# A change to a kernel

A Trainium2 kernel in Tile for eight cores. Each change is traced through the code before it is run; then its result is given, and at the end why.

## The inputs

From the reference program:

~~~python
D_MODEL = 1024
BATCH = 1
SEQ = 256
DEPTH = 2
CTX_LEN = 256
GRID_W = 64
N_MOD = 9
D_FF = 2816
NORM_EPS = 1e-6
RWKV_HEAD = 64
D_RWKV = 3 * D_MODEL // 4
RWKV_HEADS = D_RWKV // RWKV_HEAD
DECAY_RANK = 64
ICLR_RANK = 64
GATE_RANK = 128
DECAY_SCALE = 0.606531
GN_EPS = 64e-5
D_FOURIER = D_MODEL // 4
FOURIER_GROUPS = 4
FOURIER_GROUP = D_FOURIER // FOURIER_GROUPS
D_A_IN = 3 * D_RWKV + DECAY_RANK + ICLR_RANK + GATE_RANK
D_EVEN_IN = D_A_IN + D_FOURIER
D_MIX_EVEN = D_RWKV + D_FOURIER
D_CONV = 3 * D_MODEL // 4
CONV_WIDTH = 31
POOL_WIDTHS = (2, 4, 8, 16)
D_POOL = D_MODEL // 4
POOL_GROUP = D_POOL // len(POOL_WIDTHS)
D_ODD_IN = 2 * D_CONV + D_POOL
D_MIX_ODD = D_CONV + D_POOL
kernel_name = 'hybrid_rwkv7_fnet_conformer_pool_dit'
~~~

The reference program's inputs, by name, type and shape, before any split over the cores:

~~~text
x: bfloat16 [1, 256, 1024]
c: bfloat16 [1, 1024]
ctx: bfloat16 [1, 256, 1024]
c_ctx: bfloat16 [1024]
ada_w: bfloat16 [2, 1024, 9216]
ada_b: bfloat16 [2, 9216]
norm_g: bfloat16 [2, 3, 1024]
ffn1_w_gu: bfloat16 [2, 1024, 5632]
ffn1_w_down: bfloat16 [2, 2816, 1024]
ffn2_w_gu: bfloat16 [2, 1024, 5632]
ffn2_w_down: bfloat16 [2, 2816, 1024]
e_w_in: bfloat16 [1, 1024, 2816]
e_mu: bfloat16 [1, 2560]
e_w0: bfloat16 [1, 2, 768]
e_w_up: bfloat16 [1, 2, 64, 768]
e_a0: bfloat16 [1, 2, 768]
e_a_up: bfloat16 [1, 2, 64, 768]
e_g_up: bfloat16 [1, 128, 768]
e_k_k: bfloat16 [1, 768]
e_k_a: bfloat16 [1, 768]
e_r_k: bfloat16 [1, 768]
e_gn_w: bfloat16 [1, 768]
e_gn_b: bfloat16 [1, 768]
e_w_out: bfloat16 [1, 1024, 1024]
o_w_in: bfloat16 [1, 1024, 1792]
o_conv_w: bfloat16 [1, 31, 768]
o_conv_b: bfloat16 [1, 768]
o_cnorm_g: bfloat16 [1, 768]
o_pool_w: bfloat16 [1, 4, 64, 64]
o_pool_scale: bfloat16 [1, 256]
o_w_out: bfloat16 [1, 1024, 1024]
final_g: bfloat16 [1024]
~~~

## The kernel

This version passes the check below. Parts that the changes do not touch are left out, as marked.

~~~python
import numpy as np
import ml_dtypes
import concourse.bass as bass
from concourse import mybir
AX = ("core_a", "core_b", "hbm")
G8 = [list(range(8))]
BF = mybir.dt.bfloat16
F32 = mybir.dt.float32
U16 = mybir.dt.uint16
ALU = mybir.AluOpType
ACT = mybir.ActivationFunctionType
MUL, ADD, SUB, MAX = ALU.mult, ALU.add, ALU.subtract, ALU.max
def input_shard_spec():
    return {
        "x": (None, None, AX),
        "ctx": (None, None, AX),
        "norm_g": (None, None, AX),
        "final_g": (AX,),
        "ffn1_w_down": (None, AX, None),
        "ffn2_w_down": (None, AX, None),
        "o_conv_b": (None, AX),
        "o_conv_w": (None, None, AX),
# ... lines 23 to 25 left out
def _consts():
# ... lines 27 to 30 left out
    def put(name, a):
        off[name] = sum(c.shape[1] for c in cols)
        cols.append(np.asarray(a, np.float32).reshape(128, -1))
# ... lines 34 to 57 left out
    at = 2 * np.pi * np.outer(n, n) / 256.0
    for tt in range(2):
        put("ct%d" % tt, np.cos(at)[tt * 128:(tt + 1) * 128])
        put("st%d" % tt, np.sin(at)[tt * 128:(tt + 1) * 128])
    return np.concatenate(cols, 1).astype(ml_dtypes.bfloat16), off
def _pool_table():
    out = np.zeros((4, 128, 512), np.float32)
    n = 256
    for gi, w in enumerate((2, 4, 8, 16)):
        m = np.zeros((n, n))
        for t in range(n):
            lo, hi = max(t - w // 2, 0), min(t + (w - 1 - w // 2), n - 1)
            m[lo:hi + 1, t] += 1.0 / (hi - lo + 1)
            m[t, t] -= 1.0
        out[gi] = m.reshape(2, 128, n).transpose(1, 0, 2).reshape(128, 512)
    return out.astype(ml_dtypes.bfloat16)
def _core_table():
    out = np.zeros((8, 128, 2), np.float32)
    out[:6, :, 0] = 1.0
    out[6:, :, 1] = 1.0
    return out
def kernel(tc, ins, outs):
    nc = tc.nc
    V, S, PE, GP = nc.vector, nc.scalar, nc.tensor, nc.gpsimd
# ... lines 82 to 85 left out
    with tc.tile_pool(name="sb", bufs=1) as sb, \
            tc.tile_pool(name="wk", bufs=2) as wk, \
            tc.tile_pool(name="pm", bufs=4, space=bass.MemoryType.PSUM) as pm, \
            tc.tile_pool(name="px", bufs=3, space=bass.MemoryType.PSUM) as px:
        cnt = [0]
        cur = [sb]
        GLOBAL = {"ada", "gu", "dn", "ag262", "ag132", "ag256", "a2a256", "a2a128", "snd256", "snd128", "g", "sg", "u", "act256", "act128", "rb", "dg", "sq", "bb",
                  "h0", "h1", "red", "rs", "pay262", "pay132", "hl", "gb", "xt"}
        slp = [None]
        LATE = {"gg", "bon", "b1", "bg", "gw", "fab", "sgt", "sgb", "yn", "yn2"}
        def T(shape, dt=BF, name="t"):
            cnt[0] += 1
            return cur[0].tile(shape, dt, name="%s_%d" % (name, cnt[0]))
        def W(shape, dt=BF, tag="w", bufs=2, pool=None):
            cnt[0] += 1
            if pool is not None:
                return pool.tile(shape, dt, name="%s_%d" % (tag, cnt[0]), tag=tag, bufs=bufs)
            pool = wk if tag in GLOBAL else slp[0] if tag in LATE else cur[0]
            return pool.tile(shape, dt, name="%s_%d" % (tag, cnt[0]), tag=tag, bufs=bufs)
        def MM():
            cnt[0] += 1
            return pm.tile([128, 512], F32, name="mm_%d" % cnt[0], tag="mm")
        def AU():
            cnt[0] += 1
            return px.tile([128, 512], F32, name="au_%d" % cnt[0], tag="au")
# ... lines 111 to 113 left out
        def D(out, in_, after=None):
            i = nc.sync.dma_start(out=out, in_=in_)
            for a in ([] if after is None else [after]):
                tc.add_manual_dep(i.ins, a.ins.name,
                                  mybir.DependencyInfo(mybir.DependencyClass.Sync, mybir.DependencyReason.DATA),
                                  reason="bulk load behind an exchange")
            return i
        cst = T([128, carr.shape[1]], BF, "cst")
        def C(name, n=128):
            return cst[:, coff[name]:coff[name] + n]
# ... lines 124 to 129 left out
        S.dma_start(out=c8[:, 0, :], in_=ins["c"][0, :].rearrange("(p k) -> p k", p=128))
        S.dma_start(out=c8[:, 1, :], in_=ins["c_ctx"][:].rearrange("(p k) -> p k", p=128))
        S.dma_start(out=cst[:, 0:256], in_=cdram[:, 0:256])
# ... lines 133 to 137 left out
        def warm(n, after=None):
            cnt[0] += 1
            ps = px.tile([128, 512], F32, name="wm_%d" % cnt[0], tag="Y", bufs=1)
            for _ in range(n):
                m = PE.matmul(ps[:], lhsT=zt[:], rhs=zt[:].unsqueeze(1).to_broadcast([128, 4, 128]), start=True, stop=True)
                if after is not None:
                    tc.add_manual_dep(m.ins, after.ins.name, mybir.DependencyInfo(mybir.DependencyClass.NoSync, mybir.DependencyReason.DATA),
                                      reason="issue order")
        NV = 80
# ... lines 147 to 149 left out
        def vec(eng, name, src, n=1, p0=0, p1=128, after=None):
            vcol[name] = nv[0]
            i = eng.dma_start(out=vb[p0:p1, nv[0]:nv[0] + n], in_=src, allow_slow_non_contiguous=True)
            if after is not None:
                tc.add_manual_dep(i.ins, after.ins.name,
                                  mybir.DependencyInfo(mybir.DependencyClass.Sync, mybir.DependencyReason.DATA),
                                  reason="small load behind an exchange")
            nv[0] += n
        def col(ap):
            return ap.unsqueeze(1)
        def vv(name, i=0):
            return vf[:, vcol[name] + i:vcol[name] + i + 1]
# ... lines 162 to 164 left out
        def load_ada(l, js, after=None):
            for j in js:
                ada[l, j] = W([128, 8, 128], BF, "ada", 5)
                D(ada[l, j][:], ins["ada_w"][l, :, bass.ds(j * 1024 + pid * 128, 128)].rearrange("(p k) c -> p k c", p=128), after)
# ... lines 169 to 172 left out
        S.dma_start(out=vr[0:18, :], in_=ins["ada_b"].rearrange("l (j c) -> (l j) c", c=1024)[:, bass.ds(pid_a * 128, 128)])
        S.dma_start(out=vr[18:24, :], in_=ins["norm_g"].rearrange("l n p -> (l n) p"))
        D(xt[0][:], ins["x"][0].rearrange("(q p) c -> p q c", p=128))
        def load_gu(name, l, after=None, w=None, qs=(0, 1)):
            if w is None:
                w = W([128, 8, 704], BF, "gu", 2)
            for q in qs:
                D(w[:, :, q * 352:(q + 1) * 352],
                  ins[name][l, :, bass.ds(q * 2816 + pid * 352, 352)].rearrange("(k p) c -> p k c", p=128), after)
            return w
        def load_dn(name, l, after=None):
            w = W([128, 3, 1024], BF, "dn", 2)
            D(w[:, 0:2, :], ins[name][l, 0:256, :].rearrange("(k p) c -> p k c", p=128), after)
            D(w[0:96, 2, :], ins[name][l, 256:352, :], after)
            return w
        gu0 = load_gu("ffn1_w_gu", 0)
        ow = T([128, 8, 256], BF, "ow")
        owin = ins["o_w_in"][0]
        owo = T([128, 8, 128], BF, "owo")
        pw = T([128, 128], BF, "pw")
        GP.memset(pw[:], 0.0)
        pbm = T([128, 2, 256], BF, "pbm")
        mx = tc.alloc_tile_pool(name="mx", bufs=1)
        ewp = tc.alloc_tile_pool(name="ewp", bufs=1)
        ew = ewp.tile([128, 8, 768], BF, name="ew")
        wuw = mx.tile([128, 2, 128], BF, name="wuw")
        wua = mx.tile([128, 2, 128], BF, name="wua")
        gup = mx.tile([128, 128], BF, name="gup")
        ewo = mx.tile([128, 8, 128], BF, name="ewo")
        xww = mx.tile([128, 2, 256], BF, name="xww")
        GP.memset(wuw[:], 0.0)
        GP.memset(wua[:], 0.0)
        GP.memset(xww[:], 1.0)
        ewin = ins["e_w_in"][0]
        def load_ew(i, o, after=None):
            D(ew[:, :, 128 * i:128 * (i + 1)], ewin[:, bass.ds(o, 128)].rearrange("(k p) c -> p k c", p=128), after)
        def loads_b(after):
            D(cst[:, 256:], cdram[:, 256:], after)
            load_ada(0, (4, 3), after)
            D(ew[:, :, 384:640], ewin[:, 2304:2560].rearrange("(k p) c -> p k c", p=128), after)
            load_ew(1, hc * 128 + 768, after)
            load_ew(2, hc * 128 + 1536, after)
        def loads_vec(after):
            mu0 = ins["e_mu"][0]
            Q = nc.sync
            vec(Q, "mu_r", mu0[0:2304].rearrange("(j c) -> c j", j=3)[bass.ds(hc * 128, 128), :], 3, after=after)
            vec(Q, "mu_wg", mu0[2304:2560].rearrange("(j p) -> p j", p=128), 2, after=after)
            vec(Q, "a0", ins["e_a0"][0].rearrange("d c -> c d")[bass.ds(hc * 128, 128), :], 2, after=after)
            for nm in ("e_k_k", "e_k_a", "e_r_k", "e_gn_w", "e_gn_b"):
                vec(Q, nm, col(ins[nm][0][bass.ds(hc * 128, 128)]), after=after)
            for d in range(2):
                D(wuw[0:64, d, :], ins["e_w_up"][0, d, :, bass.ds(hc * 128, 128)], after)
                D(wuw[64:65, d, :], ins["e_w0"][0, d:d + 1, bass.ds(hc * 128, 128)], after)
                D(wua[64:128, d, :], ins["e_a_up"][0, d, :, bass.ds(hc * 128, 128)], after)
        def loads_c(after):
            load_ew(0, hc * 128, after)
            D(gup[:], ins["e_g_up"][0, :, bass.ds(hc * 128, 128)], after)
            load_ew(5, 2560 + (pid % 2) * 128, after)
            D(cm[:], mdram[bass.ds(pid, 1), :, :].rearrange("o p c -> p (o c)"), after)
            Q = nc.sync
            vec(Q, "final_g", col(ins["final_g"][:]), after=after)
            vec(Q, "cb", col(ins["o_conv_b"][0]), 1, 0, 96, after=after)
            vec(Q, "cg", col(ins["o_cnorm_g"][0]), 1, 0, 96, after=after)
            vec(Q, "ps", col(ins["o_pool_scale"][0]), 1, 96, 128, after=after)
            vec(Q, "cw", ins["o_conv_w"][0].rearrange("w c -> c w"), 31, 0, 96, after=after)
        cm = T([128, 2], F32, "cm")
        hm = T([128, 2], F32, "hm")
        nhalf = T([128, 4], F32, "nhalf")
        GP.memset(nhalf[:], -0.5)
        csil = T([128, 8, 2], BF, "csil")
        S.activation(csil[:].rearrange("p k s -> p s k"), c8[:], ACT.Silu)
        mod = T([128, 2, 9, 2], F32, "mod")
        gsc = T([128, 2, 3, 2], F32, "gsc")
        gate = T([128, 2, 3, 2], F32, "gate")
        def order(inst, after):
            tc.add_manual_dep(inst.ins, after.ins.name,
                              mybir.DependencyInfo(mybir.DependencyClass.NoSync, mybir.DependencyReason.DATA),
                              reason="issue order")
        def do_mod(l, j, after=None, vafter=None):
            ps = AU()
            for k in range(8):
                m = PE.matmul(ps[:, 0:2], lhsT=ada[l, j][:, k, :], rhs=csil[:, k, :], start=(k == 0), stop=(k == 7))
                if after is not None:
                    order(m, after)
            i = V.tensor_scalar(mod[:, l, j, :], ps[:, 0:2], vv("ab%d" % l, j), None, op0=ADD)
            if vafter is not None:
                order(i, vafter)
            if j % 3 == 1:
                V.tensor_scalar(gsc[:, l, j // 3, :], mod[:, l, j, :], 1.0, vv("ng", 3 * l + j // 3), op0=ADD, op1=MUL)
            if j % 3 == 2:
                V.tensor_scalar(gate[:, l, j // 3, :], mod[:, l, j, :], 0.5 if j != 5 else 1.0, None, op0=MUL)
        ps = AU()
        PE.matmul(ps[:, 0:24], lhsT=vr[:], rhs=cst[0:24, coff["ident"]:coff["ident"] + 24], start=True, stop=True)
        V.tensor_copy(vf[:, 0:24], ps[:, 0:24])
        do_mod(0, 1)
        do_mod(0, 0)
        h = [None, None]
        for s in (1, 0):
            ps = AU()
            for q in range(2):
                PE.matmul(ps[:, q * 128:(q + 1) * 128], lhsT=xt[s][:, q, :], rhs=C("ident"), start=True, stop=True)
            h[s] = W([128, 256], F32, "h%d" % s, 3 - s)
            V.tensor_copy(h[s][:], ps[:, 0:256])
        NT = {0: 256, 1: 256, 2: 128, 3: 128}
        hcur = {}
        pays = {}
        def hv(s):
            return hcur[s] if s > 0 else h[0][:]
        def stats(src, dst, np_=128, eps=1024e-6 / 8, bias=0.0):
            sq = W([128, 256], BF, "sq")
            nt = src.shape[-1]
            if np_ < 128:
                V.memset(sq[:], 0.0)
            S.activation(sq[0:np_, 0:nt], src, ACT.Square, bias=bias)
            ps = AU()
            nq = nt // 128
            for q in range(nq):
                PE.matmul(ps[:, q:q + 1], lhsT=sq[:, q * 128:(q + 1) * 128], rhs=C("ones", 1), start=True, stop=True)
            return V.tensor_scalar(dst, ps[:, 0:nq], eps, None, op0=ADD)
        def allgather(pay, w, stream):
            if w == 256:
                ag = W([128, 8, 262], BF, "ag262", 2)[:, :, 0:256]
            else:
                ag = W([128, 8, w], BF, "ag%d" % w, {262: 2, 132: 3, 130: 2}.get(w, 1))[:]
            with tc.collective(replica_groups=G8, shared_outs=[ag], sems=1, stream=stream) as cc:
                inc = cc.remote_dma_broadcast_einops(ag.bitcast(U16), pay[:].bitcast(U16), remote_sem=cc.sems[0], repeat="R p f -> S p R f")
                last["trig"] = cc.last_trigger
                cc.wait_inc(cc.sems[0], inc, acquire=[ag])
            return ag
        def alltoall(src, stream, nt, after=None):
            if nt == 256:
                ag = W([128, 8, 262], BF, "ag262", 2)[:, :, 0:256]
            else:
                ag = W([128, 8, nt], BF, "a2a%d" % nt, 2)[:]
            with tc.collective(replica_groups=G8, shared_outs=[ag], sems=1, stream=stream) as cc:
                inc = cc.remote_dma_broadcast_einops(ag, src[:], remote_sem=cc.sems[0], rearrange="R p S f -> S p R f")
                last["trig"] = cc.last_trigger
                if after is not None:
                    order(cc.last_trigger, after)
                cc.wait_inc(cc.sems[0], inc, acquire=[ag])
            return ag
        def norm_send(s, l, n):
            nt, ms = NT[s], int(s == 1)
            w = nt + 2 + nt // 64
            pay = W([128, w], BF, "pay%d" % w, 3)
            src = hv(s)
            V.tensor_scalar(pay[:, 0:nt], src, gsc[:, l, n, ms:ms + 1], None, op0=MUL)
            V.tensor_copy(pay[:, nt:nt + 1], mod[:, l, 3 * n, ms:ms + 1])
            V.memset(pay[:, nt + 1:nt + 2], 0.0)
            last["pay%d" % s] = stats(src, pay[:, nt + 2:w].bitcast(F32))
            return allgather(pay, w, "s%d" % s)
        def rstd_tok(st, after=None):
            nq = st.shape[-1]
            red = W([128, 2], F32, "red")
            last["red"] = V.reduce_sum(red[:, 0:nq], st.rearrange("p r t -> p t r"), axis=mybir.AxisListType.X)
            if after is not None:
                order(last["red"], after)
            rs = W([128, 2], F32, "rs")
            GP.tensor_tensor(rs[:, 0:nq], red[:, 0:nq], nhalf[:, 0:nq], op=ALU.pow)
            return rs
        def rstd_hl(rs, nq, nch, after=None):
            hl = W([128, 2, 2], BF, "hl", 3)
            i = V.tensor_scalar(hl[:, 0, 0:nq], rs[:, 0:nq], float(np.sqrt(nch)), None, op0=MUL)
            if after is not None:
                order(i, after)
            V.scalar_tensor_tensor(hl[:, 1, 0:nq], rs[:, 0:nq], float(np.sqrt(nch)), hl[:, 0, 0:nq], op0=MUL, op1=SUB)
            return hl
        def rstd_rows(hl, nq, psum=False):
            ps = AU()
            for q in range(nq):
                for e in range(2):
                    PE.matmul(ps[:, q * 128:(q + 1) * 128], lhsT=hl[:, e, q:q + 1].to_broadcast([128, 128]), rhs=C("ident"),
                              start=(e == 0), stop=(e == 1))
            if psum:
                return ps
            rb = W([128, 256], F32, "rb", 3)
            S.copy(rb[:, 0:nq * 128], ps[:, 0:nq * 128])
            return rb
        def rstd_bcast(st, nch, after=None):
            nq = st.shape[-1]
            return rstd_rows(rstd_hl(rstd_tok(st, after), nq, nch), nq)
        MT = ((0, 128), (128, 128), (256, 96))
        def ffn(s, l, n, gu, dn, hn, bbs=None, own=True):
            nt, ms = NT[s], int(s == 1)
            ag = pays[s]
            act = W([128, 3, nt], BF, "act%d" % nt, 2)
            rb = None
            pend = []
            half = nt == 128
            st = ag[:, :, nt + 2:].bitcast(F32)
            if half:
                rs = rstd_tok(st, last.get("comb3") if s == 2 else None)
                last["red%d" % s] = last["red"]
                if s == 3:
                    last["red3"] = last["red"]
                    yield
                hl = rstd_hl(rs, 1, 1024)
            for i, (m0, mn) in enumerate(MT):
                pg = AU() if s == 3 and i == 0 else MM()
                pu = pg if half else MM()
                uo = 256 if half else 0
                nw = nt + 1 if own else nt
                for q, ps, o in ((0, pg, 0), (1, pu, uo)):
                    for k in range(8):
                        last["gu%d" % s] = PE.matmul(ps[0:mn, o:o + nw], lhsT=gu[:, k, q * 352 + m0:q * 352 + m0 + mn], rhs=ag[:, k, 0:nw],
                                                     start=(k == 0), stop=(k == 7))
                if half and s == 2 and i == 0:
                    yield
                if rb is None:
                    rb = rstd_rows(hl, 1) if half else rstd_bcast(st, 1024)
                    last["red%d" % s] = last["red"]
                if own:
                    bb = W([128, 2], F32, "bb", 8)
                    bbs.append(bb)
                    V.tensor_scalar(bb[0:mn, 0:1], pg[0:mn, nt:nt + 1], 1.0, None, op0=MUL)
                    V.tensor_copy(bb[0:mn, 1:2], pu[0:mn, uo + nt:uo + nt + 1])
                bb = bbs[i]
                g = W([128, 256], F32, "g", 2)[0:mn, 0:nt]
                u = W([128, 256], F32, "u", 2)[0:mn, 0:nt]
                sg = W([128, 256], F32, "sg", 2)[0:mn, 0:nt]
                gi = V.tensor_tensor(g, pg[0:mn, 0:nt], rb[0:mn, 0:nt], op=MUL)
                if half and s == 2 and i == 2:
                    order(gi, last["red3"])
                last["silu"] = S.activation(sg, g, ACT.Silu, bias=bb[0:mn, 0:1])
                if i == 0:
                    last["sil%d" % s] = last["silu"]
                V.tensor_tensor(u, pu[0:mn, uo:uo + nt], rb[0:mn, 0:nt], op=MUL)
                pend.append((act[0:mn, i, :], u, bb[0:mn, 1:2], sg))
                while len(pend) > (1 if half and i < 2 else 0):
                    o_, u_, b_, sg_ = pend.pop(0)
                    V.scalar_tensor_tensor(o_, u_, b_, sg_, op0=ADD, op1=MUL)
                if half and i < 2:
                    yield
            yield
            snd = W([128, 8, nt], BF, "snd%d" % nt, 1 if nt == 256 else 2)
            per = 512 // nt
            nb = 8 // per
            def evac(m2, ps):
                dst = snd[:, m2 * per:m2 * per + per, :].rearrange("p a b -> p (a b)")
                if m2 % 2 == 0:
                    S.copy(dst, ps[:])
                else:
                    last["dve"] = last["snd%d" % s] = V.tensor_copy(dst, ps[:])
            def down(ps, m2, e, i):
                m = m2 * per + e
                m0, mn = MT[i]
                last["dn%d" % s] = PE.matmul(ps[:, e * nt:(e + 1) * nt], lhsT=dn[0:mn, i, m * 128:(m + 1) * 128], rhs=act[0:mn, i, :],
                                             start=(i == 0 and (e == 0 or nt == 256)), stop=(i == 2), skip_group_check=(nt == 128))
            if nt == 256:
                for m2 in range(nb):
                    ps = MM()
                    for e in range(per):
                        for i in range(3):
                            down(ps, m2, e, i)
                    evac(m2, ps)
                    if m2 == nb // 2 - 1:
                        yield
            else:
                pss = [MM() for _ in range(nb)]
                for i in range(2):
                    for m2 in range(nb):
                        for e in range(per):
                            down(pss[m2], m2, e, i)
                yield
                for m2 in range(nb):
                    for e in range(per):
                        down(pss[m2], m2, e, 2)
                    evac(m2, pss[m2])
            rc = alltoall(snd, "s%d" % s, nt)
            yield
            ps = AU()
            for k in range(8):
                PE.matmul(ps[:, 0:nt], lhsT=C("ident"), rhs=rc[:, k, :], start=(k == 0), stop=(k == 7))
            o = hn[:] if s < 2 else hn[:, (s - 2) * 128:(s - 1) * 128]
            last["comb%d" % s] = V.scalar_tensor_tensor(o, ps[:, 0:nt], gate[:, l, n, ms:ms + 1], hcur[s], op0=MUL, op1=ADD)
            hcur[s] = o
            yield
        PEQ = {mybir.EngineType.PE}
        def step(g, k=1):
            for _ in range(k):
                next(g)
        def send(s, l, n):
            pays[s] = norm_send(s, l, n)
        def set_halves():
            hcur[2], hcur[3] = h[0][:, 0:128], h[0][:, 128:256]
        def ffn_chain(stages, post, mods=(), hook=None, warmup=7):
            set_halves()
            gens = []
            for l, n, gu, dn in stages:
                hn = W([128, 256], F32, "h0", 3)
                bbs = []
                gens.append((ffn(2, l, n, gu, dn, hn, bbs=bbs), ffn(3, l, n, gu, dn, hn, bbs=bbs, own=False)))
            for s in (2, 3):
                send(s, *stages[0][0:2])
            warm(warmup)
            for i, (a, b) in enumerate(gens):
                nxt = i + 1 < len(gens)
                step(a, 2 if i else 3)
                step(b)
                step(a)
                step(b)
                if not nxt and hook is not None:
                    hook(last["sil2"])
                step(a, 2)
                step(b, 3)
                step(a)
                step(b)
                if nxt:
                    send(2, *stages[i + 1][0:2])
                else:
                    post(2)
                for j in (mods[i] if i < len(mods) else ()):
                    do_mod(*j)
                warm(6)
                step(b)
                if nxt:
                    step(gens[i + 1][0])
                    send(3, *stages[i + 1][0:2])
                else:
                    post(3)
            h[0] = hn
        def outproj(pay, w, gcol, s, l, mods=(), mid=None, pause=6):
            ag = allgather(pay, 256, "s%d" % s)
            if mid is not None:
                mid()
            for j in mods:
                do_mod(*j, vafter=last["u2"])
            warm(pause)
            hn = W([128, 256], F32, "h%d" % s, 3 - s)
            for hf in range(2):
                ps = AU()
                tk = slice(hf * 128, hf * 128 + 128)
                for k in range(8):
                    PE.matmul(ps[:, 0:128], lhsT=w[:, k, :], rhs=ag[:, k, tk], start=(k == 0), stop=(k == 7))
                V.scalar_tensor_tensor(hn[:, tk], ps[:, 0:128], gcol, h[s][:, tk], op0=MUL, op1=ADD)
            h[s] = hn
        half_ka = T([128, 4], F32, "half_ka")
        ha0 = T([128, 2], F32, "ha0")
        mus = T([128, 5, 2], F32, "mus")
        rkb = T([128, 128], BF, "rkb")
        dm = ewp.tile([128, 5, 2, 128], BF, name="dm")
        def mixer_consts():
            order(V.tensor_copy(hm[:], C("hm", 2)), last["pay1"])
            order(V.tensor_copy(vf[:, 24:36], vb[:, 24:36]), last["pay1"])
            V.tensor_scalar(half_ka[:, 0:1], vv("e_k_a"), 0.5, None, op0=MUL)
            V.tensor_scalar(half_ka[:, 1:2], vv("e_k_a"), -0.5, 1.0, op0=MUL, op1=ADD)
            V.tensor_scalar(ha0[:], vf[:, vcol["a0"]:vcol["a0"] + 2], 0.5, None, op0=MUL)
            m5 = vf[:, vcol["mu_r"]:vcol["mu_r"] + 5]
            V.tensor_scalar(mus[:, :, 0], m5, -1.0, 1.0, op0=MUL, op1=ADD)
            V.tensor_scalar(mus[:, :, 1], m5, 0.5, None, op0=MUL)
            V.tensor_scalar(rkb[:], C("blk"), vv("e_r_k"), None, op0=MUL)
            for mi in (3, 1, 2, 0, 4):
                for e in range(2):
                    S.activation(dm[:, mi, e, :], C("ident"), ACT.Copy, scale=mus[:, mi, e:e + 1])
        def proj_mm(ag, w0):
            ps = MM()
            for k in range(8):
                last["proj0"] = PE.matmul(ps[:, 0:257], lhsT=ew[:, k, w0:w0 + 128], rhs=ag[:, k, 0:257], start=(k == 0), stop=(k == 7))
            return ps
        def proj_post(ps, rb, mi, th=None):
            bb = W([128, 1], F32, "zb", 3, pool=ewp)
            V.tensor_copy(bb[:], ps[:, 256:257])
            z = T([128, 256], BF, "z")
            if mi is None:
                t0 = W([128, 256], F32, "zt", 1, pool=ewp)
                V.tensor_tensor(t0[:], ps[:, 0:256], rb[:], op=MUL)
                S.activation(z[:], t0[:], ACT.Identity, bias=bb[:])
                return z
            zp = W([128, 258], BF, "zp", 3, pool=ewp)
            V.tensor_tensor(zp[:, 1:257], ps[:, 0:256], rb[:], op=MUL)
            V.tensor_scalar(zp[:, 0:258:257], ps[:, 256:257].to_broadcast([128, 2]), -1.0, None, op0=MUL)
            p2 = AU()
            PE.matmul(p2[:, 0:256], lhsT=dm[:, mi, 0, :], rhs=zp[:, 1:257], start=True, stop=False)
            PE.matmul(p2[:, 0:256], lhsT=dm[:, mi, 1, :], rhs=zp[:, 0:256], start=False, stop=False)
            PE.matmul(p2[:, 0:256], lhsT=dm[:, mi, 1, :], rhs=zp[:, 2:258], start=False, stop=True)
            if th is not None:
                S.activation(th, p2[0:64, 0:256], ACT.Tanh, bias=bb[0:64])
            S.activation(z[:], p2[:, 0:256], ACT.Identity, bias=bb[:])
            return z
        def proj(ag, rb, w0, mi):
            return proj_post(proj_mm(ag, w0), rb, mi)
        def rsq_heads(sq, scale, lo, tag):
            ps = AU()
            for q in range(2):
                PE.matmul(ps[:, 2 * q:2 * q + 2], lhsT=sq[:, q * 128:(q + 1) * 128], rhs=C("hm", 2), start=True, stop=True)
            t = W([128, 4], F32, tag + "a", 2)
            V.tensor_scalar(t[:], ps[:, 0:4], scale, lo, op0=MUL, op1=(MAX if scale == 1.0 else ADD))
            t2 = W([128, 4], F32, tag + "b", 2)
            GP.tensor_tensor(t2[:], t[:], nhalf[:], op=ALU.pow)
            wx = W([128, 4, 64], BF, tag + "w", 2)
            V.tensor_copy(wx[:], t2[:].unsqueeze(2).to_broadcast([128, 4, 64]))
            po = AU()
            for q in range(2):
                PE.matmul(po[:, q * 128:(q + 1) * 128], lhsT=wx[:, 2 * q:2 * q + 2, :].rearrange("p h x -> p (h x)"), rhs=C("ident"), start=True, stop=True)
            return po
        def features(s, f):
            lat = s == 0
            ag = pays[s]
            pz = [proj_mm(ag, 384), proj_mm(ag, 128)]
            rb = rstd_bcast(ag[:, :, 258:262].bitcast(F32), 1024)
            yield
            wad = proj_post(pz[0], rb, 3, xww[0:64, s, :])
            k = proj_post(pz[1], rb, 1)
            yield
            pw_ = MM()
            for q in range(2):
                PE.matmul(pw_[:, q * 256:(q + 1) * 256], lhsT=xww[:, s, q * 128:(q + 1) * 128], rhs=wuw[:].rearrange("p d c -> p (d c)"), start=True, stop=True)
            thw = W([128, 2, 2, 128], BF, "thw", 1, pool=ewp)
            S.activation(thw[:].rearrange("p q d c -> p (q d c)"), pw_[:], ACT.Tanh, scale=0.5)
            yield
            pcs = MM()
            for d in range(2):
                for q in range(2):
                    o = pcs[:, d * 256 + q * 128:d * 256 + q * 128 + 128]
                    PE.matmul(o, lhsT=thw[:, q, d, :], rhs=C("mi%d" % d), start=True, stop=False)
                    PE.matmul(o, lhsT=C("ones"), rhs=C("mi%d" % d), start=False, stop=True)
            LS = -0.3032655
            we = T([128, 2, 4, 66], BF, "we")
            GP.memset(we[:], 1.0)
            c4 = pcs[:].rearrange("p (d c t) -> p d c t", d=2, t=64)
            S.activation(we[:, 0, :, 1:65], c4[:, 0], ACT.Exp, scale=LS)
            S.activation(we[:, 1, :, 0:64], c4[:, 1], ACT.Exp, scale=LS)
            wi = W([128, 2, 256], BF, "wi", 1, pool=ewp)
            S.activation(wi[:].rearrange("p d t -> p (d t)"), pcs[:], ACT.Exp, scale=-LS)
            wcs = T([128, 2, 4, 1], F32, "wcs")
            S.activation(wcs[:, 0], c4[:, 0, :, 63:64], ACT.Exp, scale=LS)
            S.activation(wcs[:, 1], c4[:, 1, :, 0:1], ACT.Exp, scale=LS)
            f["wcs"] = wcs
            yield
            kkr = W([128, 256], BF, "kkr", 1, pool=ewp)
            V.tensor_scalar(kkr[:], k[:], vv("e_k_k"), None, op0=MUL)
            sq = W([128, 256], BF, "kksq", 1, pool=ewp)
            V.tensor_tensor(sq[:], kkr[:], kkr[:], op=MUL)
            prn = rsq_heads(sq, 1.0, 1e-24, "rn")
            yield
            pa_ = MM()
            for d in range(2):
                PE.matmul(pa_[:, d * 256:(d + 1) * 256], lhsT=wua[:, d, :], rhs=wad[:], start=True, stop=True)
            tha = W([128, 2, 256], BF, "tha", 1, pool=ewp)
            for d in range(2):
                S.activation(tha[:, d, :], pa_[:, d * 256:(d + 1) * 256], ACT.Tanh, bias=ha0[:, d:d + 1], scale=0.5)
            v = proj(ag, rb, 256, 2)
            yield
            f["k"], f["v"] = k, v
            if lat:
                f["r"] = proj(ag, rb, 0, 0)
            kk = W([128, 256], BF, "kk", 1, pool=ewp)
            V.tensor_tensor(kk[:], kkr[:], prn[:, 0:256], op=MUL)
            yield
            aa = W([128, 2, 256], BF, "aa", 1, pool=ewp)
            V.tensor_scalar(aa[:], tha[:], 0.5, 0.5, op0=MUL, op1=ADD)
            kf = W([128, 2, 256], BF, "kf", 1, pool=ewp)
            V.tensor_scalar(kf[:], tha[:], half_ka[:, 0:1], half_ka[:, 1:2], op0=MUL, op1=ADD)
            def b2(t):
                return t[:].unsqueeze(1).to_broadcast([128, 2, 256])
            kd = T([128, 2, 256], BF, "kd")
            bq = W([128, 2, 256], BF, "bq", 1, pool=ewp)
            V.tensor_tensor(kd[:], kf[:], b2(k), op=MUL)
            V.tensor_tensor(bq[:], aa[:], b2(kk), op=MUL)
            kx = T([128, 2, 256], BF, "kx")
            qx = T([128, 2, 256], BF, "qx")
            last["kx%d" % s] = V.tensor_tensor(kx[:], kd[:], wi[:], op=MUL)
            V.tensor_tensor(qx[:], bq[:], wi[:], op=MUL)
            f["kx"], f["qx"] = kx, qx
            yield
            ng_ = 4 if lat else 2
            pr = T([128, 2, ng_, 256], BF, "pr")
            for d in range(2):
                for hh in range(ng_):
                    zr = slice(64, 128) if hh % 2 == 0 else slice(0, 64)
                    GP.memset(pr[zr, d, hh, :], 0.0)
            def v5(a):
                return a.rearrange("p (c t) -> p c t", t=64)
            for d in range(2):
                ex = we[:, d, :, 0:64] if d == 0 else we[:, d, :, 1:65]
                ic = we[:, d, :, 1:65] if d == 0 else we[:, d, :, 0:64]
                for hh in range(2):
                    r_ = slice(hh * 64, hh * 64 + 64)
                    V.tensor_tensor(v5(pr[r_, d, hh, :]), v5(kk[r_, :]), ex[r_], op=MUL)
                    if lat:
                        V.tensor_tensor(v5(pr[r_, d, 2 + hh, :]), v5(f["r"][r_, :]), ic[r_], op=MUL)
            f["pr"] = pr
            yield
            if lat:
                ksum = W([128, 256], BF, "ksum", 1, pool=ewp)
                GP.tensor_tensor(ksum[:], kd[:, 0, :], kd[:, 1, :], op=ADD)
                xx = W([128, 256], BF, "xx", 1, pool=mx)
                last["xx"] = GP.tensor_tensor(xx[:], ksum[:], f["r"][:], op=MUL)
                gd = proj(ag, rb, 512, 4)
                fu = proj(ag, rb, 640, None)
                def later():
                    sgt = W([128, 256], BF, "sgt", 1)
                    S.activation(sgt[:], gd[:], ACT.Tanh, scale=0.5)
# ... lines 666 to 684 left out
        def scan_group(s, d, f, X, Y, res):
            lat = s == 0
            P_ = slp[0] if lat else mx
# ... lines 688 to 697 left out
            def bc(m, n):
                return m.unsqueeze(1).to_broadcast([128, n, 128])
            def cc(name, n):
                return C(name, 64).unsqueeze(1).to_broadcast([128, n, 64])
            def unit64(out, o, lhsT, rhs):
                for c in range(2):
                    r_ = slice(c * 64, c * 64 + 64)
                    m = PE.matmul(out[r_, o:o + rhs.shape[-1]], lhsT=lhsT[r_], rhs=rhs[r_], start=True, stop=True)
                return m
# ... lines 707 to 716 left out
            for b in range(2):
# ... lines 718 to 725 left out
                if b not in ve:
                    PE.matmul(ps[:, 384:512], lhsT=v[:, sl], rhs=C("ident"), start=True, stop=True)
                    t = T([128, 128], BF, "ve")
                    S.copy(t[:], ps[:, 384:512])
                    ve[b] = t
                for c in range(2):
                    S.activation(kqe[:, b, c].rearrange("p a x -> p (a x)"), ps[:, 0:256], ACT.Copy, scale=hm[:, c:c + 1])
                S.copy(pb[:, 2 * b:2 * b + 2, 0:64], ps[:, 256:384].rearrange("p (h x) -> p h x", x=64))
            yield
            li = W([128, 4, 64], BF, "li", 2, pool=P_)
# ... lines 736 to 741 left out
            tn = W([128, 4, 64], BF, "tn", 4, pool=P_)
            S.copy(tn[:].rearrange("p u t -> p (u t)"), ps[:, 0:256])
            ps = MM()
            for u in range(4):
# ... lines 746 to 749 left out
            for l in range(2, 7):
# ... lines 751 to 756 left out
                if l < 6:
# ... lines 758 to 760 left out
                    tn = W([128, 4, 64], BF, "tn", 4, pool=P_)
                    S.copy(tn[:].rearrange("p u t -> p (u t)"), pa_[:, 0:256])
                pb_ = AU()
                for u in range(4):
                    unit64(pb_, u * 64, n2[:, u, :], tt[:, u, :])
                tt = W([128, 4, 64], BF, "tt", 4, pool=P_)
                S.copy(tt[:].rearrange("p u t -> p (u t)"), pb_[:, 0:256])
                yield
                if l == 2 and lat:
# ... lines 770 to 785 left out
            for b in range(2):
                pp = MM()
                PE.matmul(pp[:, 0:256], lhsT=C("ident"), rhs=bc(C("ident"), 2), start=True, stop=False)
                PE.matmul(pp[:, 0:256], lhsT=ge[:, b, :], rhs=kqe[:, b, :, 1, :], start=False, stop=True)
                S.copy(phi[:, 2 * b:2 * b + 2, :].rearrange("p c x -> p (c x)"), pp[:, 0:256])
            if lat:
                rft = W([128, 2, 128], BF, "rft", 2, pool=P_)
# ... lines 793 to 805 left out
            X = X[d] if lat else None
            for ci in (range(4) if d == 0 else range(3, -1, -1)):
# ... lines 808 to 821 left out
                X = Xn
                yield
            res[d] = X
        def lockstep(gens):
            gens = list(gens)
            while gens:
                for g_ in list(gens):
                    try:
                        next(g_)
                    except StopIteration:
                        gens.remove(g_)
        def fourier(u):
            ab = W([128, 2, 256], BF, "fab", 1)
            for tt in range(2):
                ps = AU()
                PE.matmul(ps[:, 0:256], lhsT=u[:, tt * 128:(tt + 1) * 128], rhs=C("fc", 256), start=True, stop=True)
                S.copy(ab[:, tt, :], ps[:, 0:256])
            ps = AU()
            i = 0
            for tt in range(2):
                for q, nm in ((0, "ct"), (1, "st")):
                    PE.matmul(ps[:, 0:256], lhsT=ab[:, tt, q * 128:(q + 1) * 128], rhs=C("%s%d" % (nm, tt), 256), start=(i == 0), stop=(i == 3))
                    i += 1
            return ps
        w_od = {}
        def hook_ctx(after):
            pass
        def hook_lat(after):
            load_ada(0, (2,), after)
            dn0.append(load_dn("ffn1_w_down", 0, after))
            loads_b(after)
# ... lines 853 to 923 left out
        slp[0] = tc.alloc_tile_pool(name="sl", bufs=1, reuse_waits="tile")
        Yt = px.tile([128, 512], F32, name="Yt", tag="Y", bufs=1)
# ... lines 926 to 933 left out
        yb = W([128, 256], BF, "yb", 1)
        S.copy(yb[0:64, :], Yt[0:64, 0:256])
        V.tensor_copy(yb[64:128, :], Yt[64:128, 256:512])
        pyc = AU()
# ... lines 938 to 947 left out
        def tap_weights():
            for w in range(31):
                sc_ = vf[0:96, vcol["cw"] + w:vcol["cw"] + w + 1]
                idt = cst[0:96, coff["ident"]:coff["ident"] + 96]
                if w % 2:
                    i = S.activation(dgw[:, w, :], idt, ACT.Copy, scale=sc_)
                else:
                    i = V.tensor_scalar(dgw[:, w, :], idt, sc_, None, op0=MUL)
                order(i, last["mix"])
# ... lines 957 to 959 left out
        od = tc.alloc_tile_pool(name="od", bufs=1, reuse_waits="tile")
# ... lines 961 to 963 left out
        def loads_3(after):
            w3["gu"] = load_gu("ffn2_w_gu", 1, after)
# ... lines 966 to 970 left out
        OD = (("gb", 96, 96), ("ga", 0, 96), ("q", 192, 64))
        ob = {nm: W([128, 1], F32, "ob" + nm, 1) for nm, _, _ in OD}
        ozz = {}
        def odd_proj(hf, which=OD):
            ag = pays[2 + hf]
            for nm, c0, mn in which:
# ... lines 977 to 980 left out
                else:
                    ps = px.tile([128, 512], F32, name="oq", tag="Y", bufs=1)
                ozz[nm, hf] = ps
                nw = 129 if hf == 0 else 128
                for k in range(8):
                    PE.matmul(ps[0:mn, 0:nw], lhsT=ow[:, k, c0:c0 + mn], rhs=ag[:, k, 0:nw], start=(k == 0), stop=(k == 7))
        def odd_post(hf):
            if hf == 0:
                rs = rstd_tok(pays[2][:, :, 130:132].bitcast(F32), last["comb3"])
            else:
                rs = ozz["rs"]
            hl = rstd_hl(rs, 1, 1024, last["pay3"])
            if hf == 1:
                odd_proj(1, OD[0:2])
            rb = rstd_rows(hl, 1)
            if hf == 1:
                odd_proj(1, OD[2:3])
            else:
                warm(5)
                ozz["rs"] = rstd_tok(pays[3][:, :, 130:132].bitcast(F32))
            if hf == 1:
# ... lines 1002 to 1005 left out
            if hf == 0:
                for nm, c0, mn in OD:
                    i = V.tensor_scalar(ob[nm][0:mn], ozz[nm, 0][0:mn, 128:129], 0.5 if nm != "q" else 1.0, None, op0=MUL)
                    order(i, last["pay3"])
            for nm, c0, mn in OD:
                t0[nm] = W([128, 128], F32, "ot" + nm, 2)
                i = V.tensor_tensor(t0[nm][0:mn], ozz[nm, hf][0:mn, 0:128], rb[0:mn, 0:128], op=MUL)
                if hf == 0 and nm == "ga":
                    order(i, last["red"])
# ... lines 1015 to 1022 left out
        def post1(s):
            if s == 3:
                odd_proj(0, OD[0:2])
            send(s, 1, 1)
            if s == 3:
                odd_proj(0, OD[2:3])
# ... lines 1029 to 1046 left out
        for tt in range(2):
            PE.matmul(ps[:, tt * 128:(tt + 1) * 128], lhsT=qt[:, tt * 128:(tt + 1) * 128], rhs=pw[:], start=True, stop=True)
        S.copy(qm[:].rearrange("p a b -> p (a b)"), ps[:, 0:256])
        ps = AU()
        for tt in range(2):
            PE.matmul(ps[:, 0:256], lhsT=qm[:, tt, :], rhs=pbm[:, tt, :], start=(tt == 0), stop=(tt == 1))
        S.activation(mix1[96:128, :], ps[96:128, 0:256], ACT.Copy, scale=vf[96:128, vcol["ps"]:vcol["ps"] + 1])
        warm(6)
        rb = rstd_rows(rstd_hl(rstd_tok(cag.bitcast(F32)), 2, 768), 2, psum=True)
        u2 = W([128, 256], F32, "u2", 1)
        for hf in range(2):
            tk = slice(hf * 128, hf * 128 + 128)
            last["u2"] = V.tensor_tensor(u2[0:96, tk], u1[0:96, tk], rb[0:96, tk], op=MUL)
            S.activation(mix1[0:96, tk], u2[0:96, tk], ACT.Silu, scale=vf[0:96, vcol["cg"]:vcol["cg"] + 1])
        outproj(mix1, owo, gate[:, 1, 1, 0:1], 0, 1, [(1, 6), (1, 7), (1, 8)])
        def final(s):
# ... lines 1063 to 1068 left out
            PE.matmul(ps[:, 0:128], lhsT=fin[:], rhs=C("ident"), start=True, stop=True)
            S.copy(fpay[:, 0:128], ps[:, 0:128])
            stats(src, fpay[:, 128:130].bitcast(F32))
            fag = allgather(fpay, 130, "s%d" % s)
# ... lines 1073 to 1082 left out
~~~

## The check

Each version is built for the chip and then run in the instruction-level simulator with its race detector on. The run must end, and the outputs must be finite and agree with the reference within bounds. A version can fail by a data race, a semaphore race, a deadlock, NaN or inf, wrong values, a read of memory that it has not written, or a refusal by the build. The simulator fills memory that was never written with NaN and refuses most reads of bytes that still belong to an earlier tile. Tile gives a tile its slot at its first write; tiles of one tag take their slots in the order in which the code first writes them, while other ready work may be reordered; a deadlock over slots is found when the kernel is built.

## Change 1, to the kernel above

~~~diff
--- before.py
+++ after.py
@@ -379,7 +379,12 @@
                 if half and s == 2 and i == 0:
                     yield
                 if rb is None:
-                    rb = rstd_rows(hl, 1) if half else rstd_bcast(st, 1024)
+                    if half:
+                        rbp = rstd_rows(hl, 1, psum=True)
+                        rb = W([128, 256], F32, "rb", 3)
+                        S.copy(rb[:, 0:nt], rbp[:, 0:nt])
+                    else:
+                        rbp = rb = rstd_bcast(st, 1024)
                     last["red%d" % s] = last["red"]
                 if own:
                     bb = W([128, 2], F32, "bb", 8)
@@ -390,7 +395,7 @@
                 g = W([128, 256], F32, "g", 2)[0:mn, 0:nt]
                 u = W([128, 256], F32, "u", 2)[0:mn, 0:nt]
                 sg = W([128, 256], F32, "sg", 2)[0:mn, 0:nt]
-                gi = V.tensor_tensor(g, pg[0:mn, 0:nt], rb[0:mn, 0:nt], op=MUL)
+                gi = V.tensor_tensor(g, pg[0:mn, 0:nt], (rbp if i == 0 else rb)[0:mn, 0:nt], op=MUL)
                 if half and s == 2 and i == 2:
                     order(gi, last["red3"])
                 last["silu"] = S.activation(sg, g, ACT.Silu, bias=bb[0:mn, 0:1])
~~~

### Trace

1. Hunk one: in `ffn`, for the half streams (nt = 128), `rstd_rows(hl, 1, psum=True)` now returns the PSUM tile `rbp` (tag "au", 3 slots); `rb` (tag "rb", 3 slots, F32 [128,256]) is allocated in `ffn` and filled by `S.copy(rb[:, 0:nt], rbp[:, 0:nt])`. For nt = 256, `rbp = rb = rstd_bcast(...)`. Hunk two: the multiply that gives `g` reads `rbp` when i == 0, else `rb`.

2. Names and shapes. `rstd_rows` with nq = 1 writes `ps[:, 0:128]` by two matmuls, start on e = 0 and stop on e = 1. The copy reads columns 0:128 and the `g` multiply reads `rbp[0:128, 0:128]`. All were written. `rbp` is assigned in the same branch as `rb`, on i = 0; later trips use `rb`, and `(rbp if i == 0 else rb)` needs `rbp` only at i = 0. `ffn` is a generator, so both locals survive yields.

3. Operands of the changed instruction. At i = 0 it is `V.tensor_tensor(g, pg[0:mn, 0:nt], rbp[0:mn, 0:nt], op=MUL)`. `pg` is `AU() if s == 3 and i == 0 else MM()`: PSUM in either case. `rbp` is `AU()`: PSUM too. Does VectorE accept two tensor inputs from PSUM? The Trainium skill's PSUM page says a VectorE instruction may take at most one tensor input from PSUM; given two, the chip reads the second as zeros and reports no error. Neither operand is a pointer scalar: each is [128, 128], so the exception for those does not apply.

4. Is there a passing line of that shape? The conv tail uses `rstd_rows(..., psum=True)`, but there the other input is `u1[0:96, tk]`. The printed line `u1` has its allocation left out; if `u1` is in SBUF, that use has one PSUM input. `rsq_heads` returns PSUM, and its consumer is `V.tensor_tensor(kk[:], kkr[:], prn[:, 0:256], op=MUL)` with `kkr` from `W(..., BF, "kkr", pool=ewp)`, SBUF. Other printed multiplies that read PSUM pair it with an SBUF tile, such as `pg` with the old `rb`, `pu` with `rb`, `ps` with `rb` in `proj_post`. In `outproj`, `V.scalar_tensor_tensor(hn[:, tk], ps[:, 0:128], gcol, h[s][:, tk], ...)` has one PSUM tensor as well. So the changed line is the one printed VectorE instruction with two PSUM tensors.

5. Who reaches it? `ffn_chain` builds every generator with s = 2 or 3, hence `half` is true and the line is met on i = 0 of each. For nt = 256, `rbp` is the SBUF `rb` and nothing changes. The first chain runs, so the instruction is certainly built.

6. Slots of "au". Stream 3 at i = 0 holds `pg` in one au slot and now `rbp` in a second until the `g` multiply, where formerly the release of the rows tile followed `S.copy`. Can three slots block? `rbp` is read by `S.copy` and the `g` multiply; both depend on `pg`'s matmuls and the rows matmuls, all issued before. The next AU users come afterwards in program order, so a third slot or the release serves them. No cycle appears on printed lines; `ffn_pair` is not visible.

7. Bank conflict. `S.copy` (ScalarE) and the multiply (VectorE) both read `rbp`'s bank. Reads against reads collide too, by the same page. Tile serializes pairs of two engines in one bank within a tensor, so the reads are ordered. The copy precedes the multiply in the trace, so some of the intended saving is lost, but nothing races.

8. Buffer "rb". Three slots as before, with one first write per `ffn` stage, now `S.copy(rb[:, 0:nt], ...)`, the same size as in `rstd_rows`. With psum=True, `rstd_rows` returns before its own `W(..., "rb", 3)`, so no second tile of the tag is taken. The reads by `u` at each i and by `g` at i = 1, 2 cover columns 0:128 only. No unwritten bytes.

9. Consequence of step 3. Either the instruction's operand rule refuses two PSUM tensor inputs when the kernel is built, or, if let through, the second input reads as zeros, `g` becomes 0, and silu(bias) gives wrong finite values for rows 0:128 of each core's 352 hidden units. The check includes refusal for operands the hardware rules do not allow, and the memory space of both operands is known at build. Whether the builder tests this is not printed, so some weight stays on wrong values.

10. Weighing. Slots, banks, names and buffers close. The certain fault is the `g` multiply at i = 0 with `pg` and `rbp` both in PSUM, in every half-stream stage. The forecast is a refusal at build, with wrong values the next most likely result; a pass would require that neither the builder nor the simulator follows the rule.

Verdict before the run: the build refuses it (chance of passing: 13 in 100).

### Result

The version was refused by the build.

~~~text
AssertionError: tensor_tensor: in0 and in1 cannot both be in PSUM; an instruction reads at most one non-scalar input from PSUM (copy one to SBUF first)
~~~

## Trying a fix

Step 3 found it: the message's in0 is `pg[0:mn, 0:nt]` and in1 is `rbp` at i == 0 in the half streams, both PSUM. One must come from SBUF; staging `pg` in `g` keeps the multiply independent of the ScalarE copy of the rows.

~~~diff
--- before.py
+++ after.py
@@ -396,5 +396,9 @@
                 u = W([128, 256], F32, "u", 2)[0:mn, 0:nt]
                 sg = W([128, 256], F32, "sg", 2)[0:mn, 0:nt]
-                gi = V.tensor_tensor(g, pg[0:mn, 0:nt], (rbp if i == 0 else rb)[0:mn, 0:nt], op=MUL)
+                gin = pg[0:mn, 0:nt]
+                if half and i == 0:
+                    V.tensor_copy(g, gin)
+                    gin = g
+                gi = V.tensor_tensor(g, gin, (rbp if i == 0 else rb)[0:mn, 0:nt], op=MUL)
                 if half and s == 2 and i == 2:
                     order(gi, last["red3"])
~~~

At i == 0 the half streams now multiply SBUF `g` by PSUM `rbp`, in place at equal F32 positions; every other multiply pairs `pg` with SBUF `rb`. The new copy is the first write of the same `g` tile, so tag "g" keeps its order and 2 slots. The remaining risk is `rbp` holding one of the 3 "au" slots until the multiply while stream 3's `pg` holds another; no cycle shows, so a pass is likely. Chance of passing: 89 in 100.

The patched version passed the check.

The run confirms that the operand fault is gone, with `rbp` still in its "au" slot and no deadlock or race; it was not run on a chip. The patch cures the fault and keeps the direct read of `rbp` at i == 0, at the price of a second VectorE instruction. The claim before the diff that the multiply stays "independent of the ScalarE copy" is false: Tile serializes `S.copy` and the multiply, both on `rbp`'s bank.

## Why change 1 failed

The rule that decides the case is that one VectorE instruction reads at most one non-scalar input from PSUM; the Trainium skill's page on PSUM states it, and the build tests it. Before the change these lines kept to it, because `rstd_rows(hl, 1)` copied the rows into the SBUF tile `rb`, so that `pg` was the one PSUM input at every i.

On a chip. The build refuses this version, so no program exists and nothing reaches a chip.

The trace in hindsight. The forecast was right. Step 3 decided it by finding the pool of each operand, and step 5 showed that every half stream meets the line. Step 4 stands where it calls the changed line "the one printed VectorE instruction with two PSUM tensors"; its remark on `u1` rested on a left-out allocation. Step 6 is false where it says that both readers of `rbp` depend on `pg`'s matmuls: the `S.copy` reads only `rbp` and depends on the rows matmuls. The result settles step 9's open doubt: the builder tests the operand rule, so the wrong-values branch never arises. The failing version never ran, but the patched version keeps its `rbp` and `rb` tiles and passes, which agrees with the verdict of steps 6 to 8 on slots, banks and buffers. The slip in step 6 does not bear on the verdict.

To carry over. When a change lets a VectorE instruction with two tensor inputs read a PSUM tile directly instead of its SBUF copy, check which memory the other tensor input is in, since only one may be PSUM; a pointer scalar does not count.
